# A change to a kernel

A Trainium2 kernel in Tile. Each change is traced through the code before it is run; then its result is given, and at the end why.

## The inputs

From the reference program:

~~~python
D_MODEL = 1024
BATCH = 1
SEQ = 512
DEPTH = 1
MLA_HEADS = 8
MLA_Q_RANK = 384
MLA_KV_RANK = 256
MLA_NOPE_DIM = 64
MLA_ROPE_DIM = 32
MLA_V_DIM = 64
MLA_QK_DIM = MLA_NOPE_DIM + MLA_ROPE_DIM
FOX_HEADS = 8
FOX_HEAD_DIM = 64
FOX_WIDTH = FOX_HEADS * FOX_HEAD_DIM
MIX_WIDTH = MLA_HEADS * MLA_V_DIM + FOX_WIDTH
ROPE_THETA = 10000.0
BLOCK_Q = 128
IN_SPLITS = (MLA_Q_RANK, MLA_KV_RANK, MLA_ROPE_DIM, FOX_WIDTH, FOX_WIDTH, FOX_WIDTH, FOX_HEADS)
IN_WIDTH = sum(IN_SPLITS)
PEER_HEADS = 8
N_KEYS = 128
N_EXPERTS = N_KEYS * N_KEYS
PEER_QDIM = 256
PEER_HALF = PEER_QDIM // 2
PEER_TOPK = 16
PEER_CHUNK = 64
EPS = 1e-6
kernel_name = "hybrid_mla_fox_peer_adaln_layer"
_drawn_inputs = setup_inputs
def setup_inputs(seed: int = 0) -> dict:
    key = jax.random.key(seed)
    ks = jax.random.split(key, 24)
    f32 = jnp.float32
    D = D_MODEL
    def nrm(k, shape, scale):
        return jax.random.normal(k, shape, f32) * scale
    def gain(k, n):
        return 1.0 + 0.02 * jax.random.normal(k, (n,), f32)
    x = jax.random.normal(ks[0], (BATCH, SEQ, D), f32)
    c = jax.random.normal(ks[1], (BATCH, D), f32)
    offset = jax.random.randint(ks[2], (BATCH, 1), 0, 1024, dtype=jnp.int32)
    positions = (offset + jnp.arange(SEQ, dtype=jnp.int32)[None, :]).astype(jnp.int32)
    return {
        "x": x,
        "c": c,
        "positions": positions,
        "w_ada": nrm(ks[3], (D, 6 * D), 0.5 * D ** -0.5),
        "b_ada": nrm(ks[4], (6 * D,), 0.01),
        "norm1_g": gain(ks[5], D),
        "w_in": nrm(ks[6], (D, IN_WIDTH), D ** -0.5),
        "mla_qa_g": gain(ks[7], MLA_Q_RANK),
        "mla_kva_g": gain(ks[8], MLA_KV_RANK),
        "w_uq": nrm(ks[9], (MLA_Q_RANK, MLA_HEADS * MLA_QK_DIM), MLA_Q_RANK ** -0.5),
        "w_ukv": nrm(ks[10], (MLA_KV_RANK, MLA_HEADS * (MLA_NOPE_DIM + MLA_V_DIM)), MLA_KV_RANK ** -0.5),
        "mla_q_g": gain(ks[11], MLA_QK_DIM),
        "mla_k_g": gain(ks[12], MLA_QK_DIM),
        "fox_q_g": gain(ks[13], FOX_HEAD_DIM),
        "fox_k_g": gain(ks[14], FOX_HEAD_DIM),
        "b_f": 2.0 + 0.5 * jax.random.normal(ks[15], (FOX_HEADS,), f32),
        "w_o": nrm(ks[16], (MIX_WIDTH, D), MIX_WIDTH ** -0.5),
        "norm2_g": gain(ks[17], D),
        "w_pq": nrm(ks[18], (D, PEER_HEADS * PEER_QDIM), D ** -0.5),
        "sub_keys": nrm(ks[19], (PEER_HEADS, 2, N_KEYS, PEER_HALF), PEER_HALF ** -0.5),
        "peer_u": nrm(ks[20], (N_EXPERTS, D), D ** -0.5),
        "peer_v": nrm(ks[21], (N_EXPERTS, D), PEER_HEADS ** -0.5),
    }
def setup_inputs(seed=0):
    import zlib
    import numpy as np
    out = dict(_drawn_inputs(seed))
    spreads = {}
    factors = {'b_ada': 5.929,
     'norm1_g': 8.0,
     'mla_qa_g': 8.0,
     'mla_kva_g': 8.0,
     'mla_q_g': 8.0,
     'mla_k_g': 8.0,
     'fox_q_g': 8.0,
     'fox_k_g': 8.0,
     'b_f': 4.512,
     'norm2_g': 6.703}
    for name, (base, spread) in spreads.items():
        noise = np.random.default_rng([zlib.crc32(name.encode()), seed]).standard_normal(out[name].shape)
        drawn = base * np.exp(spread * noise) if base else spread * noise
        out[name] = __import__('jax').numpy.asarray(drawn.astype(out[name].dtype))
    for name, factor in factors.items():
        out[name] = (out[name] * factor).astype(out[name].dtype)
    return out
~~~

## The kernel

This version passes the check below.

~~~python
import math
from contextlib import ExitStack
import numpy as np
import concourse.bass as bass
import concourse.bacc as bacc
import concourse.tile as tile
from concourse import mybir
from concourse.bass_utils import run_bass_kernel_spmd
F32 = mybir.dt.float32
F32R = mybir.dt.float32r
F16 = mybir.dt.float16
I32 = mybir.dt.int32
U16 = mybir.dt.uint16
AF = mybir.ActivationFunctionType
OP = mybir.AluOpType
AX = mybir.AxisListType
PSUM = bass.MemoryType.PSUM
P = 128
S = 512
D = 1024
KD = D // P
NT = S // P
H = 8
QR, KVR, ND, RD, VD = 384, 256, 64, 32, 64
QK = ND + RD
FD = 64
EPS = 1e-6
NK = 128
TOPK = 16
NE = NK * NK
PAIRS = [(a, b) for a in range(TOPK) for b in range(TOPK) if (a + 1) * (b + 1) <= TOPK]
NP = len(PAIRS)
BIG = 1e30
SPARSE = 3
DENSE = [0, 1, 2]
ND_T = len(DENSE) * P
GT = 16
NG = ND_T // GT
GI = 8
GSCALE = 4096.0
OT = 8
AHEAD = 15
def pair_runs():
    runs, col, a = [], 0, 0
    while a < TOPK:
        nb = TOPK // (a + 1)
        a2 = a
        while a2 < TOPK and TOPK // (a2 + 1) == nb:
            a2 += 1
        runs.append((col, a, a2 - a, nb))
        col += (a2 - a) * nb
        a = a2
    return runs
def pipe(tasks, lag=1):
    live, tasks, n = [], iter(tasks), 0
    while True:
        t = next(tasks, None)
        if t is not None:
            live.append((n, t))
        elif not live:
            return
        for s, g in reversed(live):
            if (n - s) % lag == 0 and next(g, live) is live:
                live = [x for x in live if x[1] is not g]
        n += 1
        yield
class Layer:
    def __init__(self, ctx, tc, I, out):
        self.tc, self.nc, self.I, self.out = tc, tc.nc, I, out
        pool = lambda name, bufs=1, **k: ctx.enter_context(tc.tile_pool(name=name, bufs=bufs, **k))
        self.cp = pool("cp")
        self.w8p = pool("w8", 6)
        self.k4p = pool("k4", 23)
        self.k3p = pool("k3", 6)
        self.k2p = pool("k2", 7)
        self.wk = pool("wk", 2)
        self.ps = pool("ps", 8, space=PSUM)
        self.dr = pool("dr", 1, space=bass.MemoryType.DRAM)
    def bank(self, shape=(P, 512), name="bank"):
        return self.ps.tile(list(shape), F32, name=name, tag="bank")
    def k4(self, shape, name, dt=F32):
        return self.k4p.tile(list(shape), dt, name=name, tag="k4")
    def k3(self, shape, name, dt=F32):
        return self.k3p.tile(list(shape), dt, name=name, tag="k3")
    def k2(self, shape, name, dt=F32):
        return self.k2p.tile(list(shape), dt, name=name, tag="k2")
    def w8(self, shape, name, dt=F32):
        return self.w8p.tile(list(shape), dt, name=name, tag="w")
    def sm(self, shape, name, dt=F32, bufs=None):
        return self.wk.tile(list(shape), dt, name=name, tag=name, **({"bufs": bufs} if bufs else {}))
    def rsqrt(self, out, ss, n, inv):
        g = self.nc.gpsimd
        t = self.sm([P, 16], "rst", bufs=4)[:, :n]
        g.tensor_scalar(t, ss, inv, EPS, op0=OP.mult, op1=OP.add)
        g.tensor_tensor(out=out, in0=t, in1=self.mhalf[:, :n], op=OP.pow)
    def transposes(self, srcs, evac, rows=P):
        for j0 in range(0, len(srcs), 4):
            n = min(4, len(srcs) - j0)
            pb = self.bank()
            for j in range(n):
                self.nc.tensor.transpose(pb[:rows, j * P:(j + 1) * P], srcs[j0 + j], self.ident)
            evac(j0, n, pb[:rows, :n * P].rearrange("p (n t) -> p n t", n=n))
    def ecopy(self, dst, src, i=0):
        if i % 2:
            self.nc.vector.tensor_copy(dst, src)
        else:
            self.nc.scalar.copy(dst, src)
    def into(self, dst, i=0):
        return lambda j, n, p: self.ecopy(dst[:, j:j + n, :], p, i + j // 4)
    def scaled(self, dst, a, b=None):
        def f(j, n, p):
            for q in range(n):
                d, s, x = dst[:, j + q, :], p[:, q, :], j + q
                if x % 2:
                    if b is None:
                        self.nc.vector.tensor_scalar(d, s, a[:, x:x + 1], None, op0=OP.mult)
                    else:
                        self.nc.vector.tensor_scalar(d, s, a[:, x:x + 1], b[:, x:x + 1], op0=OP.mult, op1=OP.add)
                else:
                    self.nc.scalar.activation(d, s, AF.Identity, scale=a[:, x:x + 1],
                                              bias=0.0 if b is None else b[:, x:x + 1])
        return f
    def mm(self, pb, lhs, rhs, kd):
        for k in range(kd):
            self.nc.tensor.matmul(pb, lhs(k), rhs(k), start=(k == 0), stop=(k == kd - 1))
    def setup(self):
        nc, cp, I = self.nc, self.cp, self.I
        v = nc.vector
        self.csb = cp.tile([P, KD], F32, name="csb")
        nc.sync.dma_start(self.csb, I["c"])
        self.cols = cp.tile([P, 6 * KD], F32, name="cols")
        nc.scalar.dma_start(self.cols, I["cols"])
        nc.scalar.activation(self.csb, self.csb, AF.Silu)
        self.x = [None] * NT
        self.mods, self.last_load = {}, None
        self.mhalf = cp.tile([P, 16], F32, name="mhalf")
        v.memset(self.mhalf, -0.5)
        jp = self.k4([P, P], "jp")
        nc.gpsimd.iota(jp, pattern=[[1, P]], base=0, channel_multiplier=-1, allow_small_or_imprecise_dtypes=True)
        self.ident = cp.tile([P, P], F32, name="ident")
        v.tensor_scalar(self.ident, jp, 0.0, None, op0=OP.is_equal)
        self.tri = cp.tile([P, P], F32, name="tri")
        v.tensor_scalar(self.tri, jp, 0.0, None, op0=OP.is_ge)
        self.ones = cp.tile([P, P], F32, name="ones")
        v.memset(self.ones, 1.0)
        self.mask = cp.tile([P, S], F32, name="mask")
        v.memset(self.mask, 0.0)
        v.tensor_scalar(self.mask[:, S - P:], jp, 0.0, BIG, op0=OP.is_gt, op1=OP.mult)
        self.io = cp.tile([P, P], F32, name="io")
        nc.gpsimd.iota(self.io, pattern=[[1, P]], base=0, channel_multiplier=0, allow_small_or_imprecise_dtypes=True)
        self.io16 = cp.tile([P, NK, OT], F16, name="io16")
        v.tensor_copy(self.io16, self.io[:, :, None].to_broadcast([P, NK, OT]))
        self.qcol_a = cp.tile([QK, 1], F32, name="qcol_a")
        self.qcol_b = cp.tile([FD + 2, 1], F32, name="qcol_b")
        g = cp.tile([ND, 4], F32, name="gcols")
        nc.scalar.dma_start(g, I["gcols"])
        v.memset(self.qcol_a, -QK ** -0.5)
        v.memset(self.qcol_b, 1.0)
        v.memset(self.qcol_b[FD:FD + 1], -1.0)
        v.scalar_tensor_tensor(out=self.qcol_a[:ND], in0=g[:, 0:1], scalar=-QK ** -0.5, in1=g[:, 1:2],
                               op0=OP.mult, op1=OP.mult)
        v.scalar_tensor_tensor(out=self.qcol_b[:FD], in0=g[:, 2:3], scalar=-FD ** -0.5, in1=g[:, 3:4],
                               op0=OP.mult, op1=OP.mult)
        self.latg = cp.tile([P, 5], F32, name="latg")
        nc.scalar.dma_start(self.latg, I["lat_g"])
        self.bf = cp.tile([P, H], F32, name="bf")
        nc.scalar.dma_start(self.bf, I["b_f"].to_broadcast([P, H]))
        self.logf = [cp.tile([P, H], F32, name=f"logf{i}") for i in range(NT)]
        self.rope_tables()
    def rope_tables(self):
        nc, cp, I = self.nc, self.cp, self.I
        v = nc.vector
        hf = RD // 2
        n = NT * hf
        pos = cp.tile([P, NT], I32, name="pos")
        nc.scalar.dma_start(pos, I["pos"])
        frq = cp.tile([P, hf], F32, name="frq")
        nc.scalar.dma_start(frq, I["inv_freq"].to_broadcast([P, hf]))
        rg = self.k3([P, 2 * RD], "rg")
        nc.scalar.dma_start(rg, I["rope_g"].to_broadcast([P, 2 * RD]))
        posf = cp.tile([P, NT], F32, name="posf")
        v.tensor_copy(posf, pos)
        work = self.k3([P, 5, n], "ropework")
        r, kf, rc, sn, cs = (work[:, j] for j in range(5))
        for i in range(NT):
            v.tensor_scalar(r[:, i * hf:(i + 1) * hf], frq, posf[:, i:i + 1], None, op0=OP.mult)
        magic = 1.5 * 2.0 ** 23
        v.tensor_scalar(kf, r, 1.0 / (2.0 * math.pi), magic, op0=OP.mult, op1=OP.add)
        v.tensor_scalar(kf, kf, magic, None, op0=OP.subtract)
        left = 2.0 * math.pi
        for _ in range(3):
            m, e = math.frexp(left)
            part = math.floor(m * 256) / 256 * 2.0 ** e
            left -= part
            v.scalar_tensor_tensor(out=r, in0=kf, scalar=-part, in1=r, op0=OP.mult, op1=OP.add)
        v.scalar_tensor_tensor(out=r, in0=kf, scalar=-float(np.float32(left)), in1=r, op0=OP.mult, op1=OP.add)
        top = 3.1415925
        v.tensor_scalar(rc, r, math.pi / 2, -2.0 * math.pi, op0=OP.is_gt, op1=OP.mult)
        v.scalar_tensor_tensor(out=rc, in0=r, scalar=math.pi / 2, in1=rc, op0=OP.add, op1=OP.add)
        for src, dst in ((r, sn), (rc, cs)):
            v.tensor_scalar(src, src, -top, top, op0=OP.max, op1=OP.min)
            nc.scalar.activation(dst, src, AF.Sin)
        sn, cs = (t.rearrange("p (a b) -> p a b", a=NT) for t in (sn, cs))
        self.rope = {}
        for j, name in enumerate("qk"):
            g1 = rg[:, j * RD:j * RD + hf][:, None, :].to_broadcast([P, NT, hf])
            g2 = rg[:, j * RD + hf:(j + 1) * RD][:, None, :].to_broadcast([P, NT, hf])
            c = cp.tile([P, NT, RD], F32, name="rc_" + name)
            s = cp.tile([P, NT, RD], F32, name="rs_" + name)
            v.tensor_tensor(out=c[:, :, :hf], in0=cs, in1=g1, op=OP.mult)
            v.tensor_tensor(out=c[:, :, hf:], in0=cs, in1=g2, op=OP.mult)
            v.scalar_tensor_tensor(out=s[:, :, :hf], in0=sn, scalar=-1.0, in1=g2, op0=OP.mult, op1=OP.mult)
            v.tensor_tensor(out=s[:, :, hf:], in0=sn, in1=g1, op=OP.mult)
            self.rope[name] = (c, s)
    def load(self, out, in_):
        if self.last_load is None:
            self.last_load = self.nc.sync.dma_start(out, in_)
        else:
            with self.tc.issue_after(self.last_load.ins):
                self.last_load = self.nc.sync.dma_start(out, in_)
    def wload(self, src):
        kd, n = src.shape[1:]
        step = min(4, 2048 // n)
        parts = []
        for k in range(0, kd, step):
            w = self.w8([P, min(step, kd - k), n], "w")
            self.load(w, src[:, k:min(kd, k + step), :])
            parts.append(w)
        return lambda k: parts[k // step][:, k % step, :]
    def mod_sums(self, w, n=KD):
        v = self.nc.vector
        acc = self.k3([P, 512], "macc")
        v.tensor_scalar(acc, w(0), self.csb[:, 0:1], None, op0=OP.mult)
        for k in range(1, n):
            v.scalar_tensor_tensor(out=acc, in0=w(k), scalar=self.csb[:, k:k + 1], in1=acc, op0=OP.mult, op1=OP.add)
        return acc
    def mod_cols(self, j, name, bias, gain=None, n=KD, halves=(0, 1)):
        nc = self.nc
        t = self.mods[name]
        for half in halves:
            w = self.wload(self.I["w_ada"][j, half])
            acc = self.mod_sums(w, n)
            yield
            pb = self.bank()
            cs = slice(half * 4, half * 4 + 4)
            for q in range(4):
                qs = slice(q * P, (q + 1) * P)
                for k in range(n, KD):
                    nc.tensor.matmul(pb[:, q:q + 1], w(k)[:, qs], self.csb[:, k:k + 1], start=(k == n), stop=False)
                nc.tensor.matmul(pb[:, q:q + 1], acc[:, qs], self.ones[:, 0:1], start=(n == KD), stop=True)
            nc.vector.tensor_tensor(out=t[:, cs], in0=pb[:, :4], in1=self.cols[:, bias * KD:][:, cs], op=OP.add)
            if gain is not None:
                nc.vector.scalar_tensor_tensor(out=t[:, cs], in0=t[:, cs], scalar=1.0,
                                               in1=self.cols[:, gain * KD:][:, cs], op0=OP.add, op1=OP.mult)
    def mod_row(self, j, name, row):
        nc = self.nc
        t = self.k4([P, D], name)
        self.mods[name] = t
        for half in range(2):
            c = slice(half * 512, (half + 1) * 512)
            b = self.k3([P, 512], name + "b")
            acc = self.mod_sums(self.wload(self.I["w_ada"][j, half]))
            self.load(b, self.I["rows"][row:row + 1, c].to_broadcast([P, 512]))
            yield
            pb = self.bank()
            nc.tensor.matmul(pb, self.ones, acc, start=True, stop=True)
            nc.vector.tensor_tensor(out=t[:, c], in0=pb, in1=b, op=OP.add)
    def normed_T(self, dst, x, a, b):
        nc = self.nc
        h = self.k4([P, D], "xn")
        ss, rstd = self.sm([P, 1], "nss"), self.sm([P, 1], "nrs")
        nc.scalar.activation(h, x, AF.Square, accum_out=ss)
        self.rsqrt(rstd, ss, 1, 1.0 / D)
        nc.vector.tensor_scalar(h, x, rstd, None, op0=OP.mult)
        yield
        self.transposes([h[:, k * P:(k + 1) * P] for k in range(KD)], self.scaled(dst, a, b))
    def weights(self, name, src=None):
        if name not in self.wt:
            self.wt[name] = self.wload(self.I[name] if src is None else src)
        return self.wt[name]
    def hidden(self, i, T):
        T["hT"] = self.k4([P, KD, P], "hT")
        x = self.k4([P, D], "x")
        self.load(x, self.I["x"][i * P:(i + 1) * P, :])
        yield from self.normed_T(T["hT"], x, self.mods["a1"], self.mods["b1"])
    def latent_q(self, i, T):
        nc, v = self.nc, self.nc.vector
        w = self.weights("w_c0")
        pq = self.bank()
        self.mm(pq[:, :QR], lambda k: T["hT"][:, k, :], lambda k: w(k), KD)
        T["cl"] = cl = self.k3([P, QR + KVR], "cl")
        T["ssl"] = ss = self.sm([P, 3], "ssl", bufs=NT)
        rs = self.sm([P, 1], "rslq")
        nc.scalar.activation(cl[:, :QR], pq[:, :QR], AF.Square, accum_out=ss[:, 0:1], scale=QR ** -0.5)
        self.rsqrt(rs, ss[:, 0:1], 1, 1.0)
        v.tensor_scalar(cl[:, :QR], pq[:, :QR], rs, None, op0=OP.mult)
        yield
    def latent_k(self, i, T):
        nc, v = self.nc, self.nc.vector
        n1 = KVR + RD + H
        w = self.weights("w_c1")
        pk = self.bank()
        self.mm(pk[:, :n1], lambda k: T["hT"][:, k, :], lambda k: w(k), KD)
        cl, ss = T["cl"], T["ssl"]
        kf, rs = self.sm([P, RD + H], "kf", bufs=NT), self.sm([P, 1], "rslk")
        v.tensor_copy(kf, pk[:, KVR:n1])
        nc.scalar.activation(cl[:, QR:], pk[:, :KVR], AF.Square, accum_out=ss[:, 1:2], scale=KVR ** -0.5)
        self.rsqrt(rs, ss[:, 1:2], 1, 1.0)
        v.tensor_scalar(cl[:, QR:], pk[:, :KVR], rs, None, op0=OP.mult)
        t = self.sm([P, RD], "kpsq")
        nc.scalar.activation(t, kf[:, :RD], AF.Square, accum_out=ss[:, 2:3])
        T.update(kpe=kf[:, :RD], fl=kf[:, RD:], sspe=ss[:, 2:3])
        yield
        T["lT"] = self.k3([P, 5, P], "lT")
        self.transposes([cl[:, k * P:(k + 1) * P] for k in range(5)], self.scaled(T["lT"], self.latg))
        self.forget(i, T)
    def forget(self, i, T):
        nc = self.nc
        v = nc.vector
        z, e, s2, pl = (self.sm([P, H], x) for x in ("fz", "fe", "fs", "fp"))
        v.tensor_tensor(out=z, in0=T["fl"], in1=self.bf, op=OP.add)
        v.scalar_tensor_tensor(out=e, in0=z, scalar=-1.0, in1=z, op0=OP.mult, op1=OP.min)
        nc.scalar.activation(e, e, AF.Exp)
        v.tensor_scalar(s2, e, 2.0, None, op0=OP.add)
        v.reciprocal(s2, s2)
        v.tensor_tensor(out=e, in0=e, in1=s2, op=OP.mult)
        v.tensor_tensor(out=s2, in0=e, in1=e, op=OP.mult)
        v.tensor_scalar(pl, s2, 1.0 / 17.0, None, op0=OP.mult)
        for q in (15, 13, 11, 9, 7, 5, 3):
            v.scalar_tensor_tensor(out=pl, in0=pl, scalar=1.0 / q, in1=s2, op0=OP.add, op1=OP.mult)
        v.scalar_tensor_tensor(out=pl, in0=pl, scalar=1.0, in1=e, op0=OP.add, op1=OP.mult)
        v.tensor_scalar(z, z, 0.0, None, op0=OP.min)
        v.scalar_tensor_tensor(out=self.logf[i], in0=pl, scalar=-2.0, in1=z, op0=OP.mult, op1=OP.add)
        pb = self.bank()
        for j in range(i + 1):
            nc.tensor.matmul(pb[:, :H], self.tri if j == i else self.ones, self.logf[j],
                             start=(j == 0), stop=(j == i))
        T["fcum"] = self.sm([P, H], "fcum", bufs=NT)
        v.tensor_copy(T["fcum"], pb[:, :H])
    def mla_tile(self, i, T):
        wuq, wkv = self.weights("w_uq"), self.weights("w_ukv")
        nc = self.nc
        v, g = nc.vector, nc.gpsimd
        lT = T["lT"]
        HQ = H // 2
        pq = [self.bank() for _ in range(2)]
        for a in range(2):
            self.mm(pq[a][:, :HQ * QK], lambda k: lT[:, k, :], lambda k: wuq(k)[:, a * HQ * QK:(a + 1) * HQ * QK], 3)
        pk, pv = self.bank(), self.bank()
        self.mm(pk, lambda k: lT[:, 3 + k, :], lambda k: wkv(k)[:, :H * ND], 2)
        self.mm(pv, lambda k: lT[:, 3 + k, :], lambda k: wkv(k)[:, H * ND:], 2)
        T["V"] = self.k4([P, 2, H, VD], "V")
        nc.scalar.copy(T["V"][:, 0].rearrange("p h d -> p (h d)"), pv)
        k3 = pk.rearrange("p (h d) -> p h d", h=H)
        q3 = [p[:, :HQ * QK].rearrange("p (h d) -> p h d", h=HQ) for p in pq]
        ss, rs = self.sm([P, 2, H], "ssa"), self.sm([P, 2, H], "rsa")
        qa, ka = self.k3([P, H, QK], "qa"), self.k3([P, H, QK], "ka")
        for a in range(2):
            nc.scalar.activation(qa[:, a * HQ:(a + 1) * HQ], q3[a], AF.Square)
        nc.scalar.activation(ka[:, :, :ND], k3, AF.Square)
        v.tensor_reduce(out=ss[:, 0], in_=qa, axis=AX.X, op=OP.add)
        v.tensor_reduce(out=ss[:, 1], in_=ka[:, :, :ND], axis=AX.X, op=OP.add)
        v.tensor_scalar(ss[:, 1], ss[:, 1], T["sspe"], None, op0=OP.add)
        self.rsqrt(rs.rearrange("p a h -> p (a h)"), ss.rearrange("p a h -> p (a h)"), 2 * H, 1.0 / QK)
        for a in range(2):
            hs = slice(a * HQ, (a + 1) * HQ)
            v.tensor_tensor(out=qa[:, hs], in0=q3[a], in1=rs[:, 0, hs][:, :, None].to_broadcast([P, HQ, QK]), op=OP.mult)
        v.tensor_tensor(out=ka[:, :, :ND], in0=k3, in1=rs[:, 1][:, :, None].to_broadcast([P, H, ND]), op=OP.mult)
        hf = RD // 2
        bc = lambda t, n: t[:, None, :].to_broadcast([P, H, n])
        c, s = (t[:, i] for t in self.rope["q"])
        t1, t2 = self.sm([P, H, RD], "t1", bufs=1), self.sm([P, H, RD], "t2", bufs=1)
        x = qa[:, :, ND:]
        g.tensor_tensor(out=t2[:, :, :hf], in0=x[:, :, hf:], in1=bc(s[:, :hf], hf), op=OP.mult)
        g.tensor_tensor(out=t2[:, :, hf:], in0=x[:, :, :hf], in1=bc(s[:, hf:], hf), op=OP.mult)
        g.tensor_tensor(out=t1, in0=x, in1=bc(c, RD), op=OP.mult)
        g.tensor_tensor(out=x, in0=t1, in1=t2, op=OP.add)
        c, s = (t[:, i] for t in self.rope["k"])
        kp = T["kpe"]
        k1, k2 = self.sm([P, RD], "k1"), self.sm([P, RD], "k2")
        g.tensor_tensor(out=k2[:, :hf], in0=kp[:, hf:], in1=s[:, :hf], op=OP.mult)
        g.tensor_tensor(out=k2[:, hf:], in0=kp[:, :hf], in1=s[:, hf:], op=OP.mult)
        g.tensor_tensor(out=k1, in0=kp, in1=c, op=OP.mult)
        g.tensor_tensor(out=k1, in0=k1, in1=k2, op=OP.add)
        g.tensor_tensor(out=ka[:, :, ND:], in0=bc(k1, RD), in1=rs[:, 1][:, :, None].to_broadcast([P, H, RD]), op=OP.mult)
        yield
        T["Ka"], T["Qa"] = self.k4([QK, H, P], "Ka"), self.k4([QK, H, P], "Qa")
        self.head_transposes(T["Ka"], ka, QK, None)
        self.head_transposes(T["Qa"], qa, QK, self.qcol_a)
    def head_transposes(self, dst, src, rows, gain):
        def ev(j, n, p):
            if gain is None:
                self.nc.vector.tensor_copy(dst[:, j:j + n, :], p)
            else:
                self.nc.scalar.activation(dst[:, j:j + n, :], p, AF.Identity, scale=gain)
        self.transposes([src[:, h, :] for h in range(H)], ev, rows)
    def fox_qk(self, i, T, j):
        nc, v = self.nc, self.nc.vector
        w = self.weights(("w_fk", "w_fq")[j])
        pb = self.bank()
        self.mm(pb, lambda k: T["hT"][:, k, :], lambda k: w(k), KD)
        p3 = pb.rearrange("p (h d) -> p h d", h=H)
        f = self.k3([P, H, FD + 2], "f")
        ss, rs = self.sm([P, H], "ssb"), self.sm([P, H], "rsb")
        nc.scalar.activation(f[:, :, :FD], p3, AF.Square)
        v.tensor_reduce(out=ss, in_=f[:, :, :FD], axis=AX.X, op=OP.add)
        self.rsqrt(rs, ss, H, 1.0 / FD)
        v.tensor_tensor(out=f[:, :, :FD], in0=p3, in1=rs[:, :, None].to_broadcast([P, H, FD]), op=OP.mult)
        yield
        nc.gpsimd.memset(f[:, :, FD + j:FD + 1 + j], 1.0)
        nc.gpsimd.tensor_copy(f[:, :, FD + 1 - j], T["fcum"])
        name = ("Kb", "Qb")[j]
        T[name] = self.k4([FD + 2, H, P], name)
        self.head_transposes(T[name], f, FD + 2, self.qcol_b if j else None)
    def fox_v(self, i, T):
        w = self.weights("w_fv")
        pb = self.bank()
        self.mm(pb, lambda k: T["hT"][:, k, :], lambda k: w(k), KD)
        self.nc.scalar.copy(T["V"][:, 1].rearrange("p h d -> p (h d)"), pb)
        yield
    def head(self, i, T, g, h):
        nc, v = self.nc, self.nc.vector
        n = (i + 1) * P
        Q, K = (("Qa", "Ka"), ("Qb", "Kb"))[g]
        A = T[i].setdefault("att", {})
        if h == 0:
            A[g] = self.sm([P, H], "amn", bufs=4), self.sm([P, H], "asm", bufs=4)
        mn, sm = A[g]
        ps = self.bank()
        for j in range(i + 1):
            nc.tensor.matmul(ps[:, j * P:(j + 1) * P], T[i][Q][:, h, :], T[j][K][:, h, :], start=True, stop=True)
        s = self.k2([P, S], "s")
        v.tensor_tensor_reduce(out=s[:, :n], in0=ps[:, :n], in1=self.mask[:, S - n:], op0=OP.add, op1=OP.min,
                               scale=1.0, scalar=3e38, accum_out=mn[:, h:h + 1])
        nc.scalar.activation(s[:, :n], s[:, :n], AF.Exp, scale=-1.0, bias=mn[:, h:h + 1], accum_out=sm[:, h:h + 1])
        yield
        pT = self.k2([P, NT, P], "pT")
        self.transposes([s[:, j * P:(j + 1) * P] for j in range(i + 1)], self.into(pT, h))
        yield
        if h % 4 == 0:
            A[g, h // 4] = self.bank()
        po = A[g, h // 4]
        p0 = (h % 4) * 2 * VD
        for j in range(i + 1):
            nc.tensor.matmul(po[:, p0:p0 + 2 * VD], pT[:, j, :], T[j]["V"][:, g, h // 2 * 2:h // 2 * 2 + 2, :],
                             start=(j == 0), stop=(j == i))
        if h % 4 < 3:
            return
        if h == 3:
            A["o", g] = self.k2([P, H, VD], "o")
        o = A["o", g]
        v.reciprocal(sm[:, h - 3:h + 1], sm[:, h - 3:h + 1])
        for q in range(4):
            x = h - 3 + q
            v.tensor_scalar(o[:, x], po[:, q * 2 * VD + (q % 2) * VD:][:, :VD], sm[:, x:x + 1], None, op0=OP.mult)
        if h < H - 1:
            return
        yield
        if g == 0:
            T[i]["oT"] = self.k4([P, KD, P], "oT")
        o = o.rearrange("p h d -> p (h d)")
        self.transposes([o[:, k * P:(k + 1) * P] for k in range(4)], self.into(T[i]["oT"][:, 4 * g:4 * g + 4, :], g))
    def heads(self, i, T):
        return [self.head(i, T, g, h) for g in range(2) for h in range(H)]
    def out_proj(self, i, T, half):
        nc = self.nc
        if half == 0:
            self.x[i] = self.k4([P, D], "x1")
            self.load(self.x[i], self.I["x"][i * P:(i + 1) * P, :])
        w = self.weights(f"w_o{half}", self.I["w_o"][half])
        cs = slice(half * 512, (half + 1) * 512)
        pb = self.bank()
        self.mm(pb, lambda k: T["oT"][:, k, :], lambda k: w(k), KD)
        t = self.k2([P, 512], "og")
        nc.vector.tensor_tensor(out=t, in0=pb, in1=self.mods["g1"][:, cs], op=OP.mult)
        nc.gpsimd.tensor_tensor(out=self.x[i][:, cs], in0=self.x[i][:, cs], in1=t, op=OP.add)
        if half == 1:
            nc.scalar.dma_start(self.xd[i], self.x[i])
        yield
    def queries(self, group, T, c):
        nc = self.nc
        n = len(group) * P
        G = T[group[0]]
        hT = G["h2T"]
        w = self.weights(f"w_pq{c}", self.I["w_pq"][c])
        keys = self.k2([P, 4, NK], "keys")
        self.load(keys, self.I["keys"][c])
        qT = self.k4([P, 4, n], "qpT")
        for j in range(4):
            pb = self.bank()
            self.mm(pb[:, :n], lambda k: w(k)[:, j * P:(j + 1) * P], lambda k: hT[k // 4][:, k % 4, :], KD)
            self.ecopy(qT[:, j, :], pb[:, :n], j)
            if j < 3:
                yield
        yield
        for a in range(len(group)):
            pb = self.bank()
            for j in range(4):
                nc.tensor.matmul(pb[:, j * NK:(j + 1) * NK], qT[:, j, a * P:(a + 1) * P], keys[:, j, :],
                                 start=True, stop=True)
            i = group[a]
            sc = T[i]["sc", c] = self.k2([P, 4, NK], "sc")
            nc.scalar.copy(sc.rearrange("p a b -> p (a b)"), pb)
    def best(self, i, T, c):
        if c == 0:
            T["tv"] = self.sm([P, H, 2, TOPK], "tv", bufs=2)
            T["ti"] = self.sm([P, H, 2, TOPK], "ti", U16, bufs=2)
        for j in range(4):
            s2 = self.sm([P, NK], "sc2", bufs=1)
            h, z = 2 * c + j // 2, j % 2
            self.top16(T["sc", c][:, j, :], s2, T["tv"][:, h, z], T["ti"][:, h, z])
    def choose(self, i, T):
        ids, gate = (self.cp.tile([P, H, TOPK], dt, name=x + str(i)) for x, dt in (("ids", I32), ("gate", F32)))
        for hh in range(2):
            hs = slice(4 * hh, 4 * hh + 4)
            yield from self.select(T["tv"][:, hs], T["ti"][:, hs], ids[:, hs], gate[:, hs])
        self.chosen[i] = tuple(t.rearrange("p h k -> p (h k)") for t in (ids, gate))
    def hidden2(self, i, group, T):
        nc = self.nc
        full = self.k4([P, KD, P], "h2Tt")
        if i == group[0]:
            T[i]["h2T"] = [self.k4([P, KD // 2, len(group) * P], "h2T") for _ in range(2)]
        hT, a = T[group[0]]["h2T"], group.index(i)
        yield from self.normed_T(full, self.x[i], self.mods["a2"], self.mods["b2"])
        for q in range(2):
            nc.gpsimd.tensor_copy(hT[q][:, :, a * P:(a + 1) * P], full[:, q * 4:(q + 1) * 4, :])
        if i == SPARSE:
            self.h2 = self.k4([P, KD, P], "h2")
            self.transposes([full[:, k, :] for k in range(KD)], self.into(self.h2))
        else:
            nc.scalar.dma_start(self.hd[i], full)
    def dense_h2(self):
        nc = self.nc
        self.hhi, self.hlo = ([self.k4([P, 2, ND_T], x, F32R) for _ in range(4)] for x in ("hhi", "hlo"))
        for i in DENSE:
            h = self.k4([P, KD, P], "h2r")
            self.load(h, self.hd[i])
            t = DENSE.index(i) * P
            for q in range(4):
                hi, lo, src = self.hhi[q][:, :, t:t + P], self.hlo[q][:, :, t:t + P], h[:, 2 * q:2 * q + 2]
                nc.scalar.copy(hi, src)
                nc.gpsimd.tensor_tensor(out=lo, in0=src, in1=hi, op=OP.subtract)
    def top16(self, src, scratch, vals, idx):
        v = self.nc.vector
        v.max(out=vals[:, :8], in_=src)
        v.max_index(out=idx[:, :8], in_max=vals[:, :8], in_values=src)
        v.match_replace(out=scratch, in_to_replace=vals[:, :8], in_values=src, imm_value=-3e38)
        v.max(out=vals[:, 8:], in_=scratch)
        v.max_index(out=idx[:, 8:], in_max=vals[:, 8:], in_values=scratch)
    def select(self, tv, ti, ids, gate):
        nc = self.nc
        v, g = nc.vector, nc.gpsimd
        R = 4
        t1 = self.sm([P, R, 2, TOPK], "tif")
        v.tensor_copy(t1.rearrange("p r z k -> p (r z k)"), ti.rearrange("p h z k -> p (h z k)"))
        v.tensor_scalar(t1[:, :, 0, :], t1[:, :, 0, :], float(NK), None, op0=OP.mult)
        cand, cid = self.sm([P, R, NP], "cand"), self.sm([P, R, NP], "cid")
        for eng, src, dst in ((v, tv, cand), (g, t1, cid)):
            for col, a, na, nb in pair_runs():
                for q in range(1 if nb == 1 else na):
                    n = na if nb == 1 else nb
                    i0 = src[:, :, 0, a:a + n] if nb == 1 else src[:, :, 0, a + q:a + q + 1].to_broadcast([P, R, n])
                    i1 = src[:, :, 1, 0:1].to_broadcast([P, R, n]) if nb == 1 else src[:, :, 1, :n]
                    c0 = col + q * n
                    eng.tensor_tensor(out=dst[:, :, c0:c0 + n], in0=i0, in1=i1, op=OP.add)
        yield
        ts, tp = self.sm([P, R, TOPK], "ts"), self.sm([P, R, TOPK], "tp", U16)
        tpf, idf = self.sm([P, R, TOPK], "tpf"), self.sm([P, R, TOPK], "idf")
        c2 = self.sm([P, NP], "c2")
        for r in range(R):
            self.top16(cand[:, r], c2, ts[:, r], tp[:, r])
        v.tensor_copy(tpf, tp)
        yield
        gs, tg = self.sm([P, R], "gs"), self.sm([P, R, TOPK], "tg")
        g.tensor_tensor(out=tg, in0=ts, in1=ts[:, :, 0:1].to_broadcast([P, R, TOPK]), op=OP.subtract)
        nc.scalar.activation(tg, tg, AF.Exp)
        for r in range(R):
            for k in range(TOPK):
                v.scalar_tensor_tensor(out=c2, in0=self.io[:, :NP], scalar=tpf[:, r, k:k + 1], in1=cid[:, r],
                                       op0=OP.is_equal, op1=OP.mult, accum_out=idf[:, r, k:k + 1])
            yield
        v.tensor_copy(ids, idf)
        v.tensor_reduce(out=gs, in_=tg, axis=AX.X, op=OP.add)
        v.reciprocal(gs, gs)
        g.tensor_tensor(out=gate, in0=tg, in1=gs[:, :, None].to_broadcast([P, R, TOPK]), op=OP.mult)
    def gate_matrix(self, i, ids, gate):
        nc = self.nc
        v = nc.vector
        e = self.k3([P, 3, P], "e")
        ei = self.sm([P, 2, P], "ei", I32, bufs=1)
        v.tensor_scalar(ei[:, 0], ids, 7, None, op0=OP.logical_shift_right)
        v.tensor_scalar(ei[:, 1], ids, NK - 1, None, op0=OP.bitwise_and)
        v.tensor_copy(e[:, :2], ei)
        nc.scalar.activation(e[:, 2], gate, AF.Copy, scale=GSCALE)
        eT = self.k3([P, 3, P], "eT")
        pb = self.bank()
        for q in range(3):
            nc.tensor.transpose(pb[:, q * P:(q + 1) * P], e[:, q], self.ident)
        v.tensor_copy(eT.rearrange("p a b -> p (a b)"), pb[:, :3 * P])
        t0 = DENSE.index(i) * P
        e16 = self.sm([P, 4, P], "e16", F16, bufs=1)
        v.tensor_copy(e16[:, :3], eT[:, :3])
        v.tensor_tensor(out=e16[:, 3], in0=eT[:, 2], in1=e16[:, 2], op=OP.subtract)
        g16 = lambda t: t.rearrange("p (j t) -> p j t", t=OT)
        for c in range(P // GT):
            st = self.w8([P, NK, GT], "gst")
            for q in range(0, GT, OT):
                o12, hl = (self.k4([P, 2, NK, OT], x, F16) for x in ("o12", "ohl"))
                bc = lambda z: e16[:, z, c * GT + q:c * GT + q + OT][:, None, :].to_broadcast([P, NK, OT])
                v.tensor_tensor(out=o12[:, 0], in0=self.io16, in1=bc(0), op=OP.is_equal)
                v.tensor_tensor(out=o12[:, 1], in0=self.io16, in1=bc(1), op=OP.is_equal)
                v.tensor_tensor(out=hl[:, 0], in0=o12[:, 0], in1=bc(2), op=OP.mult)
                nc.gpsimd.tensor_tensor(out=hl[:, 1], in0=o12[:, 0], in1=bc(3), op=OP.mult)
                for t4 in range(0, OT, 4):
                    pb = self.bank()
                    for t in range(4):
                        for z in range(2):
                            nc.tensor.matmul(pb[:, t * P:(t + 1) * P], o12[:, 1, :, t4 + t], hl[:, z, :, t4 + t],
                                             start=(z == 0), stop=(z == 1))
                    nc.scalar.activation(st[:, :, q + t4:q + t4 + 4].rearrange("p i t -> p t i"),
                                         pb.rearrange("p (t i) -> p t i", t=4), AF.Copy, scale=1.0 / GSCALE)
                yield
            g = t0 // GT + c
            nc.scalar.dma_start(self.G[:, :, g].rearrange("b j i t -> j b i t"), st.rearrange("j (b i) t -> j b i t", i=GI))
    def gather(self, table, ids, k):
        t = self.k4([P, D], "gat")
        self.nc.gpsimd.indirect_dma_start(out=t, out_offset=None, in_=self.I[table],
                                          in_offset=bass.IndirectOffsetOnAxis(ap=ids[:, k:k + 1], axis=0))
        return t
    def sparse_steps(self, i):
        nc = self.nc
        v = nc.vector
        n = H * TOPK
        ids, gate = self.chosen[i]
        a = self.cp.tile([P, n], F32, name="sact")
        w = self.cp.tile([P, n], F32, name="swgt")
        self.y = self.k4([P, D], "y")
        scr = self.k3([P, D], "scr", mybir.dt.bfloat16)
        h2 = self.h2.rearrange("p k t -> p (k t)")
        for b in range(0, n + TOPK, TOPK):
            for q in range(TOPK):
                if b < n:
                    k = b + q
                    u = self.gather("peer_u", ids, k)
                    v.tensor_tensor_reduce(out=scr, in0=u, in1=h2, op0=OP.mult, op1=OP.add, scale=1.0, scalar=0.0,
                                           accum_out=a[:, k:k + 1])
                    yield
                if b:
                    k = b - TOPK + q
                    t = self.gather("peer_v", ids, k)
                    if k == 0:
                        v.tensor_scalar(self.y, t, w[:, 0:1], None, op0=OP.mult)
                    else:
                        v.scalar_tensor_tensor(out=self.y, in0=t, scalar=w[:, k:k + 1], in1=self.y,
                                               op0=OP.mult, op1=OP.add)
                    yield
            if b < n:
                s = slice(b, b + TOPK)
                nc.scalar.activation(w[:, s], a[:, s], AF.Gelu_apprx_tanh)
                v.tensor_tensor(out=w[:, s], in0=w[:, s], in1=gate[:, s], op=OP.mult)
    def split(self, src, name, eng):
        nc = self.nc
        hi, lo = self.k4(src.shape, name + "hi", F32R), self.k4(src.shape, name + "lo", F32R)
        nc.scalar.copy(hi, src)
        eng.tensor_tensor(out=lo, in0=src, in1=hi, op=OP.subtract)
        return hi, lo
    def dense(self):
        self.ge = {}
        self.acc = None
        self.dense_h2()
        u = AHEAD
        for b in range(AHEAD):
            self.dense_u(b)
            yield
        for b in range(NK):
            self.dense_v(b)
            if u < NK and u < b + 3:
                self.dense_u(u)
                u += 1
            yield
    def dense_u(self, b):
        nc, I = self.nc, self.I
        pe = nc.tensor
        ut = self.k4([P, KD, P], "ut")
        self.load(ut, I["peer_uT"][b])
        uh, ul = self.split(ut, "u", nc.gpsimd if b < AHEAD else nc.vector)
        pa = self.bank()
        A = pa[:, :ND_T]
        for k in range(KD):
            hh, hl = self.hhi[k // 2][:, k % 2, :], self.hlo[k // 2][:, k % 2, :]
            pe.matmul(A, uh[:, k, :], hh, start=(k == 0), stop=False)
            pe.matmul(A, uh[:, k, :], hl, start=False, stop=False)
            pe.matmul(A, ul[:, k, :], hh, start=False, stop=(k == KD - 1))
        if b % 5 == 0:
            self.geb = self.w8([P, 5, ND_T], "ge5")
        self.ge[b] = self.geb[:, b % 5]
        nc.scalar.activation(self.ge[b], A, AF.Gelu_apprx_tanh)
    def dense_v(self, b):
        nc, I = self.nc, self.I
        if b % GI == 0:
            self.gt = [self.w8([P, NG // 2, GI, GT], "gt") for _ in range(2)]
            for z in range(2):
                self.load(self.gt[z], self.G[b // GI, :, z * (NG // 2):(z + 1) * (NG // 2)])
        vt = self.k4([P, D], "vt")
        self.load(vt, I["peer_v"][b * P:(b + 1) * P, :])
        vh, vl = self.split(vt, "v", nc.vector)
        w = self.ge.pop(b)
        grp = lambda t: t.rearrange("p (z g t) -> p z g t", z=2, t=GT)
        for z in range(2):
            nc.vector.tensor_tensor(out=grp(w)[:, z], in0=grp(w)[:, z], in1=self.gt[z][:, :, b % GI, :], op=OP.mult)
        whl = self.k3([P, 2, ND_T], "whl", F32R)
        wh, wl = whl[:, 0], whl[:, 1]
        nc.scalar.copy(wh, w)
        nc.vector.tensor_tensor(out=wl, in0=w, in1=wh, op=OP.subtract)
        if self.acc is None:
            self.acc = [[self.bank(name="acc") for _ in range(2)] for _ in DENSE]
        for t in range(len(DENSE)):
            ts = slice(t * P, (t + 1) * P)
            for w, v in ((wh, vh), (wh, vl), (wl, vh)):
                for half in range(2):
                    nc.tensor.matmul(self.acc[t][half], w[:, ts], v[:, half * 512:(half + 1) * 512],
                                     start=(b == 0 and w is wh and v is vh), stop=(b == NK - 1 and w is wl))
    def finish(self, i, parts, g2):
        nc = self.nc
        y, x = self.k4([P, D], "fy"), self.k4([P, D], "fx")
        nc.sync.dma_start(x, self.xd[i])
        for half, p in enumerate(parts):
            cs = slice(half * 512, (half + 1) * 512)
            nc.vector.tensor_tensor(out=y[:, cs], in0=p, in1=g2[:, cs], op=OP.mult)
            nc.gpsimd.tensor_tensor(out=y[:, cs], in0=y[:, cs], in1=x[:, cs], op=OP.add)
        nc.sync.dma_start(self.out[i * P:(i + 1) * P, :], y)
    def build(self):
        nc = self.nc
        self.setup()
        T = [{} for _ in range(NT)]
        self.hd = {i: self.dr.tile([P, KD, P], F32, name=f"hd{i}") for i in DENSE}
        self.G = self.dr.tile([NK // GI, P, NG, GI, GT], F32, name="G")
        self.g2d = self.dr.tile([1, D], F32, name="g2d")
        self.xd = [self.dr.tile([P, D], F32, name=f"xd{i}") for i in range(NT)]
        self.chosen = {}
        def run(g):
            for _ in g:
                pass
        def base(group):
            self.wt = {}
            each = lambda f, *a: [f(i, T[i], *a) for i in group]
            return (each(self.latent_q) + each(self.latent_k) + each(self.fox_qk, 0) + each(self.mla_tile)
                    + each(self.fox_qk, 1) + each(self.fox_v))
        def hiddens(group):
            return [self.hidden(i, T[i]) for i in group]
        def outs(group):
            return [self.out_proj(i, T[i], half) for half in range(2) for i in group]
        def seconds(group):
            return [self.hidden2(i, group, T) for i in group]
        def scores(group):
            for i in range(4):
                yield self.queries(group, T, i)
        def gates(group):
            yield from self.choose(group, T)
            for i in group:
                if i in DENSE:
                    yield from self.gate_matrix(i, *self.chosen[i])
        def weave(main, fill, n):
            for _ in main:
                for _ in range(n):
                    next(fill, None)
            run(fill)
        def seq(*gs):
            for g in gs:
                yield from g
        def weave(main, fill, n, skip=0, every=1, rest=True):
            for m, _ in enumerate(main):
                if m >= skip and (m - skip) % every == 0:
                    for _ in range(n):
                        next(fill, None)
            if rest:
                run(fill)
        def spread(g, n):
            for _ in g:
                for _ in range(n):
                    yield
        def tops(i):
            for c in range(4):
                self.best(i, T[i], c)
                yield
        def gates(i):
            yield from self.choose(i, T[i])
            if i in DENSE:
                yield from self.gate_matrix(i, *self.chosen[i])
        def spill():
            nc.sync.dma_start(self.g2d, self.mods["g2"][0:1, :])
            yield
        h0, h1 = hiddens([0, 1])
        for x in ("a1", "b1", "a2", "b2"):
            self.mods[x] = self.cp.tile([P, KD], F32, name=x)
        m = [f for half in range(2) for f in (self.mod_cols(0, "b1", 0, None, 6, (half,)),
                                              self.mod_cols(1, "a1", 1, 4, 6, (half,)))]
        for g in (m[0], m[1], m[0], h0, m[2], m[1], h1, m[3], m[2], m[3], h0, h1):
            next(g, None)
        weave(seq(pipe(base([0, 1]), 2), pipe(self.heads(0, T) + self.heads(1, T), 2)),
              spread(seq(self.mod_row(2, "g1", 0), self.mod_cols(3, "b2", 2), self.mod_cols(4, "a2", 3, 5),
                  self.mod_row(5, "g2", 1), spill()), 2), 1)
        self.wt = {}
        run(pipe(outs([0, 1]) + seconds([0, 1]), 2))
        weave(seq(*scores([0, 1])), spread(pipe([tops(0), tops(1)]), 4), 1, 6)
        run(pipe(hiddens([2, 3]), 1))
        fill = seq(gates(0), gates(1))
        weave(seq(pipe(base([2, 3]), 2), pipe(self.heads(2, T) + self.heads(3, T), 2)), fill, 1)
        self.wt = {}
        run(pipe(outs([2, 3]) + seconds([2, 3]), 2))
        weave(seq(*scores([2, 3])), spread(tops(2), 4), 1, 6)
        dense = self.dense()
        weave(gates(2), dense, 1, 0, 2, False)
        sparse = seq(tops(3), gates(3), self.sparse_steps(SPARSE))
        for _ in dense:
            for _ in range(2):
                next(sparse, None)
        run(sparse)
        g2 = self.k4([P, D], "g2r")
        nc.sync.dma_start(g2, self.g2d.to_broadcast([P, D]))
        self.finish(SPARSE, [self.y[:, :512], self.y[:, 512:]], g2)
        for t, i in enumerate(DENSE):
            self.finish(i, self.acc[t], g2)
def layout(x, c, positions, w_ada, b_ada, norm1_g, w_in, mla_qa_g, mla_kva_g, w_uq, w_ukv, mla_q_g, mla_k_g,
           fox_q_g, fox_k_g, b_f, w_o, norm2_g, w_pq, sub_keys, peer_u, peer_v):
    A = np.ascontiguousarray
    a = lambda t: np.asarray(t)
    kp = lambda w: A(a(w).reshape(-1, P, w.shape[-1]).transpose(1, 0, 2))
    w_in = a(w_in)
    b = np.cumsum([0, QR, KVR, RD, H * FD, H * FD, H * FD, H])
    part = [w_in[:, b[j]:b[j + 1]] for j in range(7)]
    cols = lambda w, n: A(a(w).reshape(KD, P, -1, n).transpose(2, 1, 0, 3))
    kv = a(w_ukv).reshape(KVR, H, 2, ND).transpose(0, 2, 1, 3).reshape(KVR, 2 * H * ND)
    ba = a(b_ada).reshape(6, D)
    return {
        "x": A(a(x).reshape(S, D)),
        "c": A(a(c).reshape(KD, P).T),
        "pos": A(a(positions).astype(np.int32, copy=False).reshape(NT, P).T),
        "cols": A(np.concatenate([ba[0], ba[1], ba[3], ba[4], a(norm1_g), a(norm2_g)]).reshape(-1, P).T),
        "rows": A(ba[[2, 5]]),
        "w_ada": A(a(w_ada).reshape(KD, P, 6, 2, 512).transpose(2, 3, 1, 0, 4)),
        "w_c0": kp(part[0]),
        "w_c1": kp(np.concatenate([part[1], part[2], part[6]], axis=1)),
        "w_fq": kp(part[3]), "w_fk": kp(part[4]), "w_fv": kp(part[5]),
        "lat_g": A(np.concatenate([a(mla_qa_g), a(mla_kva_g)]).reshape(5, P).T),
        "w_uq": kp(a(w_uq)), "w_ukv": kp(kv),
        "gcols": A(np.stack([a(mla_q_g)[:ND], a(mla_k_g)[:ND], a(fox_q_g), a(fox_k_g)], axis=1)),
        "rope_g": A(np.concatenate([a(mla_q_g)[ND:], a(mla_k_g)[ND:]]).reshape(1, -1)),
        "inv_freq": (10000.0 ** (-np.arange(0, RD, 2, dtype=np.float32) / RD)).astype(np.float32).reshape(1, -1),
        "b_f": A(a(b_f).reshape(1, -1)),
        "w_o": cols(w_o, 512), "w_pq": cols(w_pq, 512),
        "keys": A(a(sub_keys).reshape(4, 4, NK, P).transpose(0, 3, 1, 2)),
        "peer_u": A(a(peer_u)), "peer_v": A(a(peer_v)),
        "peer_uT": A(a(peer_u).reshape(NK, NK, KD, P).transpose(0, 3, 2, 1)),
    }
def kernel(**inputs):
    arrays = layout(**inputs)
    nc = bacc.Bacc("TRN2", target_bir_lowering=False, num_devices=1)
    I = {n: nc.dram_tensor("in_" + n, v.shape, mybir.dt.from_np(v.dtype), kind="ExternalInput").ap()
         for n, v in arrays.items()}
    out = nc.dram_tensor("out_0", (S, D), F32, kind="ExternalOutput").ap()
    with tile.TileContext(nc, schedule_with_timeline_sim=True) as tc, ExitStack() as ctx:
        Layer(ctx, tc, I, out).build()
    r = run_bass_kernel_spmd(nc, [{"in_" + n: v for n, v in arrays.items()}], core_ids=[0])
    return r.results[0]["out_0"].reshape(1, S, D)
~~~

## The check

Each version is built for the chip and then run in the instruction-level simulator with its race detector on. The run must end, and the outputs must be finite and agree with the reference within bounds. A version can fail by a data race, a semaphore race, a deadlock, NaN or inf, wrong values, a read of memory that it has not written, or a refusal by the build. The simulator fills memory that was never written with NaN and refuses most reads of bytes that still belong to an earlier tile. Tile gives a tile its slot at its first write; tiles of one tag take their slots in the order in which the code first writes them, while other ready work may be reordered; a deadlock over slots is found when the kernel is built.

## Change 1, to the kernel above

~~~diff
--- before.py
+++ after.py
@@ -39,7 +39,7 @@
 GI = 8
 GSCALE = 4096.0
 OT = 8
-AHEAD = 15
+AHEAD = 10
 def pair_runs():
     runs, col, a = [], 0, 0
     while a < TOPK:
@@ -69,10 +69,10 @@
         self.tc, self.nc, self.I, self.out = tc, tc.nc, I, out
         pool = lambda name, bufs=1, **k: ctx.enter_context(tc.tile_pool(name=name, bufs=bufs, **k))
         self.cp = pool("cp")
-        self.w8p = pool("w8", 6)
-        self.k4p = pool("k4", 23)
-        self.k3p = pool("k3", 6)
-        self.k2p = pool("k2", 7)
+        self.w8p = pool("w8", 5)
+        self.k4p = pool("k4", 26)
+        self.k3p = pool("k3", 5)
+        self.k2p = pool("k2", 6)
         self.wk = pool("wk", 2)
         self.ps = pool("ps", 8, space=PSUM)
         self.dr = pool("dr", 1, space=bass.MemoryType.DRAM)
~~~

### Trace

1. The hunks.
- `AHEAD` goes 15 to 10: number of leading `dense_u` calls, start of `u`, and the gpsimd/vector choice in `split`.
- Pools: `w8` 6→5, `k4` 23→26, `k3` 6→5, `k2` 7→6. No shape changes.

2. Space. The largest tiles per tag are 8192 B (`gst`, 128·16·4), 4096 B (k4), 3072 B (`qa`, `whl`) and 2048 B (k2). The change is −8192 + 3·4096 − 3072 − 2048 = −1024 B. The total shrinks, so space refuses nothing.

3. `w8` with five slots, early phases. `mla_tile` loads `w_uq` (768 wide, step 2, two tiles) and `w_ukv` (one tile). The fill `mod_cols` adds two. That is 5 of 5, and a fill holding only its second part makes 4. In the second base phase the fill holds at most one `gst`, giving at most 4. It fits.

4. `k3` with five. At tick 4 of the first base pipe, `cl0`, `cl1`, `f0`, `macc` and `b` are live when `lT0` wants a slot: six for five. Is this a cycle? `macc` is released by `nc.tensor.matmul(pb, self.ones, acc...)` and `b` by the following add, neither of which needs a new k3 tile. The transposes of `cl0` write banks, not `lT0`. At the `mla_tile` start, `f0` is freed by its transposes into banks (four taken of eight) and `lT0` by its matmuls. Ready work can proceed, so no cycle appears.

5. `k2` with six. In `heads` with lag 2, three `s`, three `pT` and one `o` can overlap. When `pT` of head 5 waits, the `pT` of head 3 is freed by matmuls into `po`, whose bank is already claimed, or for a new group by a bank that needs no k2 tile. The wait clears. In `queries`, `best` reads `sc` with no k2 allocation, so those tiles also drain.

6. Now `AHEAD`. The weave is `weave(gates(2), dense, 1, 0, 2, False)`: one `next(dense)` at every even m. Yields of `gates(2)`: each `select` gives 1+1+4 = 6, two halves give m = 0..11. `gate_matrix` gives two per `c`, eight `c`, so m = 12..27. Even values number 14. Before the change all 14 steps were `dense_u(0..13)`, and `dense_v(0)` came after `gates(2)` had ended.

7. With 10, the steps at m = 0, 2, ..., 18 are `dense_u(0..9)`. The eleventh step, at m = 20, enters the second loop and runs `dense_v(0)`. Has `G` been fully written then? m = 20 is `gate_matrix` yield number 8: `c` = 4, `q` = 0. The store `nc.scalar.dma_start(self.G[:, :, g]...` stands after the `q` loop, so only `c` = 0..3 are stored. With `t0` = 256, `g = t0 // GT + c` gives 16..19 stored; tiles 0 and 1 stored 0..15 earlier. Groups 20..23 are not written.

8. What does `dense_v(0)` read? `b % GI == 0`, so it loads `self.G[0, :, 0:12]` and `self.G[0, :, 12:24]` into two `gt` tiles. The second covers groups 20..23. Could dependency tracking save it? It orders a read behind writes already traced; the stores for `c` = 4..7 are traced later and become writes after that read. Nothing else initialises `G`, a DRAM tile. The read meets never-written bytes on every schedule.

9. Consequence. `gt[1]` columns for groups 20..23 would multiply `ge` by bytes never written; `wh`, `wl` would carry them into `acc[2]`, tokens 64..127 of the third dense tile. The `gt` pair is kept through `dense_v(7)`, so the late stores never reach those eight blocks. The next load, at `b` = 8, is traced after the gates finish and is complete.

10. Could a slot deadlock come first? At m = 20, `w8` holds `gst` (c=4), two `ge5` (0..4, 5..9) and two `gt`: 5 of 5. The next `gst` waits for the store of c=4, which needs no new w8 tile. The first `ge5` ends at `dense_v(4)`; `u` = 10 is issued at `b` = 8 (10 < 11), by when the old `gt` pair is gone. A middle trip holds two `ge5` and two `gt`; at `b` = 120 the last `gt` pair loads likewise. `acc` takes six banks, leaving two for gate and `dense_u` banks; each is evacuated into a tile with room. No cycle is visible.

11. Weighing. The certain fault is the load of `G` groups 20..23 before any store. Its class is a read of never-written memory; the NaN it yields is the second face of the same fault. A build deadlock from the tighter pools is the smaller possibility. Forecast: the run will fail at the `gt` load of `dense_v(0)`.

Verdict before the run: it reads memory that it has not written, or goes out of bounds (chance of passing: 3 in 100).

### Result

The version produced NaN or inf.

~~~text
NonfiniteError: G_157 has 65536 nan elements, 33.33333333333333%
~~~

## Trying a fix

Step 7 found it. `G_157` is the `G` tile; 65536 = 128·4·8·16 elements is groups 20..23, one third of the 12 groups one `gt` load reads. Repair: keep `dense_v(0)` behind the last store; the weave's spacing keeps `AHEAD` at 10.

~~~diff
--- before.py
+++ after.py
@@ -811,5 +811,5 @@
         weave(seq(*scores([2, 3])), spread(tops(2), 4), 1, 6)
         dense = self.dense()
-        weave(gates(2), dense, 1, 0, 2, False)
+        weave(gates(2), dense, 1, 0, 3, False)
         sparse = seq(tops(3), gates(3), self.sparse_steps(SPARSE))
         for _ in dense:
~~~

With spacing 3 the steps fall at m = 0, 3, ..., 27: exactly ten, `dense_u(0..9)`. `gates(2)` then resumes and traces its last store before `dense_v(0)` loads `G`. The new order moves `ge5` tiles among the `gst` tiles; at most two `ge5` are live there, leaving three of five `w8` slots. The NaN stopped the earlier run, so wrong values or a race later in the kernel remain possible, but none is visible. Chance of passing: 90 in 100.

The patched version passed the check.

The run confirms that the woven order and the pool sizes 5, 26, 5 and 6 build and agree with the reference; the patched version was not run on a chip. The patch cures the fault and keeps every hunk of the change. It gives up four of the 14 woven steps. Ten steps just meet `AHEAD = 10`; three more yields in `gates(2)` before its last store would add an eleventh step at m = 30 and put `dense_v(0)` ahead of that store again.

## Why change 1 failed

Tile orders a read only behind writes already traced, so a load of a DRAM tile must stand in code order after every store that it needs. The rule comes from Tile's dependency tracking. Before the change, `AHEAD = 15` protected these lines: all 14 woven steps were `dense_u(0..13)`. A chip would be harmed too (not run): the load would take whatever bytes DRAM held, and those gates would corrupt tokens 64..127 of the third dense tile.

The trace in hindsight. The forecast was right in place and cause. Steps 7 and 8 decided it. The message reports NaN elements, where step 11 says "Its class is a read of never-written memory"; the reported class is NaN, the second face that the step names.

Recounted, the yields (12 + 16) and the 14 even steps of step 6 hold, and so do the groups 16..19 of step 7.

The failing run got past the build, so for its order the slot doubts of steps 3, 4, 5 and 10 are settled: no space refusal and no slot deadlock. The patched version, whose order differs, passed with the same four pool sizes.

To carry over. When a change alters the order in which woven generators are traced, by their leading steps, their yields or the spacing of the weave, count the yields of both and check that every store is traced before the first load that needs its bytes.
